# A change to a kernel

A Trainium2 kernel in raw Bass. Each change is traced through the code before it is run; then its result is given, and at the end why.

## The inputs

From the reference program:

~~~python
D_MODEL = 1024
BATCH = 1
SEQ = 512
DEPTH = 1
LRU_WIDTH = D_MODEL // 2
LRU_BLOCKS = 8
LRU_BLOCK = LRU_WIDTH // LRU_BLOCKS
CONV_WIDTH = 4
LRU_C = 8.0
NSA_HEADS = 8
HEAD_DIM = 64
NSA_WIDTH = NSA_HEADS * HEAD_DIM
NSA_KV_HEADS = 2
NSA_GROUP = NSA_HEADS // NSA_KV_HEADS
KV_WIDTH = NSA_KV_HEADS * HEAD_DIM
N_BRANCH = 3
CMP_STRIDE = 16
CMP_BLOCK = 2 * CMP_STRIDE
CMP_HIDDEN = 256
SEL_BLOCK = 64
SEL_TOPK = 16
WINDOW = 512
Q_BLOCK = 128
SEL_Q_CHUNK = 16
MIX_WIDTH = LRU_WIDTH + NSA_WIDTH
IN_SPLITS = (LRU_WIDTH, LRU_WIDTH, NSA_WIDTH, KV_WIDTH, KV_WIDTH, KV_WIDTH, KV_WIDTH, KV_WIDTH, KV_WIDTH, N_BRANCH * NSA_HEADS, NSA_WIDTH)
IN_WIDTH = sum(IN_SPLITS)
ATTN_SCALE = HEAD_DIM ** -0.5
NEG_INF = -1e30
FORCE = 1e6
EPS = 1e-6
kernel_name = 'hymba_rglru_nsa_alibi_adaln_block'
~~~

The reference program's inputs, by name, type and shape:

~~~text
x: float32 [1, 512, 1024]
c: float32 [1, 1024]
w_ada: float32 [1, 1024, 3072]
b_ada: float32 [1, 3072]
norm_g: float32 [1, 1024]
w_in: float32 [1, 1024, 2840]
conv_w: float32 [1, 4, 512]
conv_b: float32 [1, 512]
w_rg_a: float32 [1, 8, 64, 64]
b_rg_a: float32 [1, 512]
w_rg_x: float32 [1, 8, 64, 64]
b_rg_x: float32 [1, 512]
lru_lambda: float32 [1, 512]
cmp_pos_k: float32 [1, 32, 64]
cmp_w1_k: float32 [1, 2048, 256]
cmp_w2_k: float32 [1, 256, 64]
cmp_pos_v: float32 [1, 32, 64]
cmp_w1_v: float32 [1, 2048, 256]
cmp_w2_v: float32 [1, 256, 64]
g_q: float32 [1, 64]
g_k_cmp: float32 [1, 64]
g_k_slc: float32 [1, 64]
g_k_win: float32 [1, 64]
g_out_lru: float32 [1, 512]
g_out_nsa: float32 [1, 512]
w_out: float32 [1, 1024, 1024]
~~~

## The kernel

This version passes the check below. Parts that the changes do not touch are left out, as marked.

~~~python
import concourse.bass as bass
from concourse import mybir
ALU = mybir.AluOpType
ACT = mybir.ActivationFunctionType
AX = mybir.AxisListType
F32 = mybir.dt.float32
F32R = mybir.dt.float32r
I32 = mybir.dt.int32
P = 128
S = 512
D = 1024
T = S // P
KC = D // P
LRU = 512
CT = LRU // P
H = 8
KV = 2
G = H // KV
HD = 64
TAPS = 4
LRU_C = 8.0
CW = 32
NCMP = 31
MASKED = -1e30
EPS = 1e-6
SCALE = HD ** -0.5
# ... lines 27 to 31 left out
NG = 24
R_CW, R_CB, R_BA, R_BX, R_LAM, R_GL, R_GN, ROWS = 0, 4, 5, 6, 7, 8, 9, 10
Q_GQ, Q_GS, Q_GW, Q_GC, Q_POSK, Q_POSV, QROWS = 0, 1, 2, 3, 4, 20, 36
PIECES = ([("in", C_XLRU, 512, k) for k in (0, 4)] + [("in", C_KCMP, 256, 0)]
          + [("in", c, 512, k) for c in (C_KSLC, C_Q, C_ZNSA, C_ZLRU) for k in (0, 4)]
          + [("out", 512 * half, 512, ct) for ct in (0, 4) for half in (0, 1)])
# ... lines 38 to 44 stand in the diff
def build(nc, x, c, w_ada, b_ada, norm_g, w_in, conv_w, conv_b, w_rg_a, b_rg_a, w_rg_x, b_rg_x, lru_lambda,
          cmp_pos_k, cmp_w1_k, cmp_w2_k, cmp_pos_v, cmp_w1_v, cmp_w2_v, g_q, g_k_cmp, g_k_slc, g_k_win,
          g_out_lru, g_out_nsa, w_out, out):
    x, out = x[0], out[0]
# ... lines 49 to 64 left out
    w_hi = [sb(f"w_hi{n}", [P, 2048], r_hl + 16384 * n, F32R) for n in range(HL)]
    w_lo = [sb(f"w_lo{n}", [P, 2048], r_hl + 16384 * n + 8192, F32R) for n in range(HL)]
# ... lines 67 to 77 left out
    lru_c = sb("lru_c", [P, CT, S], r_x2)
# ... lines 79 to 84 left out
    k_st = sb("k_st", [P, 2, KV, 2, S], r_kt, F32R)
# ... lines 86 to 91 left out
    w24 = sb("w24", [P, KC, NG], r_qs + 4096)
    w24_hi = sb("w24_hi", [P, KC, NG], r_qs + 4864, F32R)
    w24_lo = sb("w24_lo", [P, KC, NG], r_qs + 5632, F32R)
    sc_sb = [sb(f"sc_sb{n}", [P, S], at) for n, at in enumerate((r_sb, r_sb + 2048, r_bc + 2048))]
    gacc = sb("gacc", [P, D], r_gb)
# ... lines 97 to 127 left out
    ident, ones = small("ident", [P, P]), small("ones", [P, P])
# ... lines 129 to 133 left out
    c_col, c_t, c_silu = start_small("c_col", [P, KC]), start_small("c_t", [P, KC]), small("c_silu", [P, KC])
# ... lines 135 to 137 left out
    hb, sp, n4sp, p4sp, gl_half = small("hb", [P, 2, CT]), small("sp", [P, CT]), small("n4sp", [P, CT]), small("p4sp", [P, CT]), small("gl_half", [P, CT])
# ... lines 139 to 147 left out
    ps = nc.alloc_psum_tensor("ps", [P, 8, 512], F32)
    names = {}
    def sem(name):
        names[name] = nc.alloc_semaphore(name)
        return names[name]
    rows_in, c_in, small_in, w24_in, bd_in, w2_in, bg_in, w1_in, xres_in, stored = [sem(n) for n in (
        "rows_in", "c_in", "small_in", "w24_in", "bd_in", "w2_in", "bg_in", "w1_in", "xres_in", "stored")]
# ... lines 155 to 170 stand in the diff
        "kc_ready", "vc_ready", "kv_sq", "k_sum", "q_sum", "kn_ready", "v_hi", "v_ready", "kt_mm", "k_hi", "k_lo", "k_ready", "q_sq",
        "qn_ready", "gate_mm", "gate_bc")]
    (bias_d, bias_h, bias_s, bias_ready, qt_mm, q_hi, q_st_ready, cs_mm, cs_sub, cs_biased, cp_ready, ct_mm, cpt_ready, cpv_mm, o_init,
     scores_done, biased, probs, pt_done, pt_hi_done, pt_lo_done, pv_done, o_scaled, o_added,
     zn_tanh, zn_ready, n_sq, y_ready, yt_mm, yn_hi_done, yn_ready, out_mm, out_gated, out_added, part_mm, part_ready, res_added,
     pchain, dchain, achain) = [sem(n) for n in (
# ... lines 177 to 179 left out
        "yn_ready", "out_mm", "out_gated", "out_added", "part_mm", "part_ready", "res_added", "pchain", "dchain", "achain")]
    def bank(b):
        return ps[:, b, :]
    def z_wait(eng, g):
        if g % T == T - 1:
            eng.wait_ge(piece_done, PZN + 2 * (g // T + 1))
        else:
            eng.wait_ge(z_done, (T - 1) * (g // T) + g % T + 1)
# ... lines 188 to 191 left out
    def item_wait(eng, it):
        n = ITEM_OF[it]
        eng.wait_ge(raw_in[n % RAW], 16 * (n // RAW + 1))
    def raw_of(it):
        return raw[ITEM_OF[it] % RAW]
# ... lines 197 to 200 left out
    def row_loads(sp):
        sp.dma_start(rows_a[R_CW:R_CW + TAPS, :], conv_w[0]).then_inc(rows_in, 16)
        for r, v in ((R_CB, conv_b), (R_BA, b_rg_a), (R_BX, b_rg_x), (R_LAM, lru_lambda), (R_GL, g_out_lru), (R_GN, g_out_nsa)):
            sp.dma_start(rows_a[r:r + 1, :], v).then_inc(rows_in, 16)
        for r, v in ((Q_GQ, g_q), (Q_GS, g_k_slc), (Q_GW, g_k_win), (Q_GC, g_k_cmp)):
            sp.dma_start(rows_b[r:r + 1, :].rearrange("o (e d) -> o e d", e=2),
                         v.unsqueeze(1).broadcast_to([1, 2, HD])).then_inc(rows_in, 16)
        for r, v in ((Q_POSK, cmp_pos_k), (Q_POSV, cmp_pos_v)):
            sp.dma_start(rows_b[r:r + 16, :], v[0].rearrange("(j e) d -> j (e d)", e=2)).then_inc(rows_in, 16)
    def small_loads(sp):
        sp.dma_start(w24[:], w_in.rearrange("(p k) n -> p k n", k=KC)[:, :, C_GATE:C_GATE + NG]).then_inc(w24_in, 16)
        for rep in range(2):
            sp.dma_start(w2k[:, :, rep * HD:rep * HD + HD], w2_dram[0].rearrange("(k p) n -> p k n", p=P)).then_inc(w2_in, 16)
        sp.dma_start(w2v[:], w2_dram[1].rearrange("(k p) n -> p k n", p=P)).then_inc(w2_in, 16)
        sp.wait_ge(pool_setup, 2)
        for m, w in enumerate((w_rg_a, w_rg_x)):
            for e in range(2):
                sp.dma_start(bd[e * HD:e * HD + HD, m, :, e * HD:e * HD + HD],
                              w[0].rearrange("(t e) i j -> e i t j", e=2)[e]).then_inc(bd_in, 16)
    def sync_program(sp):
# ... lines 221 to 226 stand in the diff
                src, dst = w_ada.rearrange("(p k) n -> p k n", k=KC)[:, p, 0:2048], slot[:]
            elif kind == "gate":
                src = w_ada.rearrange("(p k) n -> p k n", k=KC)[:, 2 * p:2 * p + 2, 2048:3072]
                dst = slot[:].rearrange("p (k n) -> p k n", k=2)
            else:
                side, c0, n_cols, k0 = PIECES[p]
                if side == "in":
                    src = w_in.rearrange("(p k) n -> p k n", k=KC)[:, k0:k0 + 2048 // n_cols, c0:c0 + n_cols]
                else:
                    src = w_out.rearrange("(k p) n -> p k n", p=P)[:, k0:k0 + 4, c0:c0 + n_cols]
                dst = wv(slot, p)
            sp.dma_start(dst, src).then_inc(raw_in[n % RAW], 16)
            if n == 0:
                for t in range(T):
# ... lines 241 to 248 stand in the diff
                sp.dma_start(w1[:], w1_dram[0].rearrange("(k p) n -> p k n", p=P)).then_inc(w1_in, 16)
            if (kind, p) == ("gate", 2):
                sp.wait_ge(hid_mm, 1)
                sp.dma_start(w1[:], w1_dram[1].rearrange("(k p) n -> p k n", p=P)).then_inc(w1_in, 16)
        sp.wait_ge(biased, UNITS)
        sp.dma_start(x_res[:], x.rearrange("(t p) n -> p t n", p=P)).then_inc(xres_in, 16)
        for n in range(2 * T):
            half, t = n // T, n % T
            sp.wait_ge(out_added, n + 1)
            sp.dma_start(out[t * P:(t + 1) * P, half * 512:half * 512 + 512], part[:, n, :]).then_inc(stored, 16)
        sp.wait_ge(stored, 16 * 2 * T)
    def pool_program(g):
        gp = nc.gpsimd
        gp.memset(ident[:], 0.0).then_inc(pchain, 1)
        g.wait_ge(pchain, 1)
        gp.affine_select(out=ident[:], in_=ident[:], compare_op=ALU.not_equal, fill=1.0, base=0,
                         pattern=[[-1, P]], channel_multiplier=1).then_inc(pool_setup, 1)
        gp.memset(bd[:], 0.0).then_inc(pool_setup, 1)
        gp.memset(valid[:], 1.0).then_inc(pchain, 1)
        g.wait_ge(pchain, 2)
        gp.affine_select(out=valid[:], in_=valid[:], compare_op=ALU.is_ge, fill=0.0, base=-31,
                         pattern=[[0, 1]], channel_multiplier=1).then_inc(pool_setup, 1)
        def lo(p):
            g.wait_ge(hi_done, p + 1)
            item_wait(g, ("w", p))
            gp.tensor_tensor(w_lo[p % HL][:], raw_of(("w", p))[:], w_hi[p % HL][:].bitcast(F32),
# ... lines 275 to 295 stand in the diff
        gp.iota(bias_c[:, 0, :], pattern=[[16, CW]], base=31, channel_multiplier=-1,
                allow_small_or_imprecise_dtypes=True).then_inc(bias_d, 1)
        gp.memset(mask_c[:], 0.0).then_inc(bias_d, 1)
        g.wait_ge(bias_s, 2)
        g.wait_ge(bias_d, 3)
        gp.affine_select(out=bias[:, :, S - P:S], in_=bias[:, :, S - P:S], compare_op=ALU.is_ge, fill=MASKED, base=0,
                         pattern=[[0, H], [-1, P]], channel_multiplier=1).then_inc(bias_ready, 1)
        gp.affine_select(out=mask_c[:], in_=mask_c[:], compare_op=ALU.is_ge, fill=MASKED, base=-31,
                         pattern=[[P, T], [-16, CW]], channel_multiplier=1).then_inc(bias_ready, 1)
        def o_add(grp):
            i, b, kv = grp // 4, grp % 4 // 2, grp % 2
            g.wait_ge(o_scaled, grp + 1)
            o = qn[:, i, kv * 256:kv * 256 + 256].rearrange("p (g d) -> p g d", g=G)
            if grp % 4 == 0:
                g.wait_ge(o_init, i + 1)
            n = pool_n[0]
            gp.tensor_tensor(o, o, xo[grp % 2][:, :, 0:HD], ALU.add).then_inc(pchain, 1)
            pool_n[0] += 1
# ... lines 314 to 325 stand in the diff
            g.wait_ge(part_ready, n + 1)
            gp.tensor_tensor(part[:, n, :], part[:, n, :], x_res[:, t, half * 512:half * 512 + 512], ALU.add).then_inc(res_added, 1)
    def act_program(act):
        sc = nc.scalar
        act.dma_start(c_col[:], c[0].rearrange("(p k) -> p k", k=KC)).then_inc(c_in, 16)
        act.dma_start(b_mod[:], b_ada[0, 0:2048].rearrange("(s p k) -> p s k", s=2, k=KC)).then_inc(small_in, 16)
        act.dma_start(ng_col[:], norm_g[0].rearrange("(p k) -> p k", k=KC)).then_inc(small_in, 16)
        def hi(p):
            item_wait(act, ("w", p))
            if p - HL >= PO:
                act.wait_ge(part_mm, T * (p - HL - PO + 1))
            elif p >= HL:
                act.wait_ge(piece_done, p - HL + 1)
            sc.activation(w_hi[p % HL][:], raw_of(("w", p))[:], ACT.Copy).then_inc(hi_done, 1)
        act.wait_ge(c_in, 16)
        sc.activation(c_t[:], c_col[:], ACT.Tanh, scale=0.5).then_inc(c_tanh, 1)
        for t in range(T):
            act.wait_ge(x_in[t], 16)
            if t >= 1:
                act.wait_ge(ssx_ready, t)
            sc.activation(junk[:], xn[:, t, :], ACT.Square, accum_out=ss_x[:, t:t + 1]).then_inc(ssx_ready, 1)
# ... lines 347 to 366 stand in the diff
            sc.activation(lru_x[:, ct, 3:S + 3], bank(ct), ACT.Copy).then_inc(lru_x_ready, 1)
        hi(3)
        act.wait_ge(g24_done, 1)
        sc.activation(g24_t[:], ps[0:NG, 7, :], ACT.Tanh, scale=0.5).then_inc(g24_tanh, 1)
        hi(4)
        def gelu_act(w):
            hid = bank((6, 0)[w])[:, 0:4 * CW].rearrange("p (m n) -> p m n", m=2)
            act.wait_ge(hid_mm, w + 1)
            sc.activation(gl_q[:, :, 0:2 * NCMP], hid[:, :, 0:2 * NCMP], ACT.Square).then_inc(gl_sq, 1)
# ... lines 376 to 386 stand in the diff
            row = bank(t).rearrange("p (b s n) -> p b s n", b=2, s=2)
            if t >= 2:
                act.wait_ge(k_sum, t - 1)
            sc.activation(sq[t % 2][:, 0:256].rearrange("p (b n) -> p b n", b=2), row[:, :, 0, :], ACT.Square).then_inc(kv_sq, 1)
            for b in range(2):
                sc.activation(v_hl[:, b, :, t, 0:HD], row[:, b, 1, :].rearrange("p (k d) -> p k d", k=KV), ACT.Copy).then_inc(v_hi, 1)
        hi(6)
        for ct in range(CT):
            for m in range(2):
                act.wait_ge(rg_mm, 2 * ct + m + 1)
                dst = (lru_c, lru_d)[m]
                sc.activation(dst[:, ct, :], bank(m), ACT.Tanh, scale=0.5, bias=hb[:, m, ct:ct + 1]).then_inc(rg_tanh, 1)
        for b in range(2):
            act.wait_ge(kt_mm, b + 1)
            for kv in range(KV):
                a = kv * HD
                sc.activation(k_st[a:a + HD, b, kv, 0, :], ps[a:a + HD, 2 + b, :], ACT.Identity,
                              scale=gk[a:a + HD, b:b + 1]).then_inc(k_hi, 1)
        hi(7)
        gelu_act(1)
        act.wait_ge(ix_ready, 1)
        act.wait_ge(rg_tanh, 2 * CT)
        for ct in range(CT):
            sc.activation(lru_d[:, ct, :], lru_c[:, ct, :], ACT.Exp, scale=n4sp[:, ct:ct + 1], bias=n4sp[:, ct:ct + 1]).then_inc(a_ready, 1)
# ... lines 411 to 452 left out
        def z_lru(ct):
            z_wait(act, T + ct)
            act.wait_ge(one_less_a2, 1)
            if ct >= 2:
                act.wait_ge(yl_full, ct - 1)
            sc.activation(lru_x[:, 1 + ct % 2, 0:S], bank(ct % 2), ACT.Tanh, scale=0.5).then_inc(zl_tanh, 1)
        def yl_hi_part(ct):
            act.wait_ge(yl_full, ct + 1)
            act.wait_ge(lru_ss, 1)
            sc.activation(yl_hi[:, ct, :], lru_h[:, ct, :], ACT.Copy).then_inc(yl_hi_ready, 1)
        def z_nsa(t):
            z_wait(act, t)
            act.wait_ge(lru_h_ready, CT)
            sc.activation(z_silu[:, t, :], bank(t % 2), ACT.Tanh, scale=0.5).then_inc(zn_tanh, 1)
        def o_squares(t):
# ... lines 468 to 470 left out
            sc.activation(pt_sq[:], qn[:, t, :], ACT.Square, accum_out=ss_n[:, t:t + 1]).then_inc(n_sq, 1)
        def yn_hi_part(t):
            act.wait_ge(yt_mm, t + 1)
            for ct in range(CT):
                sc.activation(yn_hi[:, ct, t * P:(t + 1) * P], bank(6)[:, ct * P:(ct + 1) * P], ACT.Identity,
# ... lines 476 to 494 stand in the diff
            if u in ZN_AT:
# ... lines 496 to 508 stand in the diff
        v = nc.vector
        n_link = [0]
        def link(ins):
            n_link[0] += 1
            ins.then_inc(dchain, 1)
            dve.wait_ge(dchain, n_link[0])
        def rsqrt(dst, src, tmp):
            link(v.tensor_scalar(tmp.bitcast(I32), src.bitcast(I32), 1, None, ALU.logical_shift_right))
            link(v.tensor_scalar(dst.bitcast(I32), tmp.bitcast(I32), -1.0, MAGIC, ALU.mult, ALU.add))
            for _ in range(3):
                link(v.tensor_tensor(tmp, dst, dst, ALU.mult))
                link(v.scalar_tensor_tensor(out=tmp, in0=tmp, scalar=-0.5, in1=src, op0=ALU.mult, op1=ALU.mult))
                link(v.scalar_tensor_tensor(out=dst, in0=tmp, scalar=1.5, in1=dst, op0=ALU.add, op1=ALU.mult))
        link(v.memset(ones[:], 1.0))
# ... lines 523 to 525 left out
        link(v.scalar_tensor_tensor(out=c_silu[:], in0=c_t[:], scalar=1.0, in1=c_col[:], op0=ALU.add, op1=ALU.mult))
        v.tensor_scalar(c_silu[:], c_silu[:], 0.5, None, ALU.mult).then_inc(c_ready, 1)
        def ada_acc(k):
            item_wait(dve, ("ada", k))
            r = raw_of(("ada", k))
            if k == 0:
                dve.wait_ge(c_ready, 1)
                v.tensor_scalar(macc[:], r[:], c_silu[:, k:k + 1], None, ALU.mult).then_inc(ada_used, 1)
            else:
                dve.wait_ge(ada_used, k)
                v.scalar_tensor_tensor(out=macc[:], in0=r[:], scalar=c_silu[:, k:k + 1], in1=macc[:], op0=ALU.mult,
                                       op1=ALU.add).then_inc(ada_used, 1)
        ada_acc(0)
        dve.wait_ge(ssx_ready, T)
        link(v.tensor_scalar(ss_x[:], ss_x[:], 1.0 / D, EPS, ALU.mult, ALU.add))
# ... lines 541 to 545 left out
        v.tensor_copy(cols_a[:].rearrange("p c r -> p (c r)"), bank(5)[:, 0:CT * ROWS]).then_inc(dchain, 1)
        n_link[0] += 1
        link(v.tensor_copy(cols_b[:], bank(5)[:, CT * ROWS:CT * ROWS + QROWS]))
        lam = cols_a[:, :, R_LAM]
# ... lines 550 to 555 stand in the diff
        v.scalar_tensor_tensor(out=s1[:], in0=mod[:, 1, :], scalar=1.0, in1=ng_col[:], op0=ALU.add, op1=ALU.mult).then_inc(s1_ready, 1)
        dve.wait_ge(s1_ready, 1)
        dve.wait_ge(xt_ready, 2 * T)
        def h_lo_part(k):
            dve.wait_ge(h_hi_ready, k + 1)
            v.tensor_tensor(h_lo[:, k, :], h_f[:, k, :], h_hi[:, k, :].bitcast(F32), ALU.subtract).then_inc(h_ready, 1)
        for k in range(KC):
            v.tensor_scalar(h_f[:, k, :], xT[:, k, :], s1[:, k:k + 1], mod[:, 0, k:k + 1], ALU.mult, ALU.add).then_inc(h_full, 1)
            dve.wait_ge(h_full, k + 1)
            h_lo_part(k)
        dve.wait_ge(h_ready, KC)
        dve.wait_ge(lam_exp, 1)
        link(v.tensor_scalar(lam_s[:], lam_e[:], 2.0, None, ALU.add))
# ... lines 569 to 571 left out
        link(v.tensor_scalar(sp[:], lam_2[:], 1.0 / 15, None, ALU.mult))
        for odd in (13, 11, 9, 7, 5, 3):
            link(v.scalar_tensor_tensor(out=sp[:], in0=sp[:], scalar=1.0 / odd, in1=lam_2[:], op0=ALU.add, op1=ALU.mult))
        link(v.scalar_tensor_tensor(out=sp[:], in0=sp[:], scalar=1.0, in1=lam_s[:], op0=ALU.add, op1=ALU.mult))
        link(v.tensor_scalar(lam_2[:], lam, -1.0, 0.0, ALU.mult, ALU.max))
        link(v.scalar_tensor_tensor(out=sp[:], in0=sp[:], scalar=2.0, in1=lam_2[:], op0=ALU.mult, op1=ALU.add))
        link(v.tensor_scalar(p4sp[:], sp[:], LRU_C / 2, None, ALU.mult))
        link(v.tensor_scalar(n4sp[:], sp[:], -LRU_C / 2, None, ALU.mult))
        for m, r in enumerate((R_BA, R_BX)):
# ... lines 581 to 583 left out
        for b, r in enumerate((Q_GS, Q_GW, Q_GC)):
            ins = v.scalar_tensor_tensor(out=gk[:, b:b + 1], in0=cols_b[:, Q_GQ:Q_GQ + 1], scalar=SCALE,
                                         in1=cols_b[:, r:r + 1], op0=ALU.mult, op1=ALU.mult)
            if b == 2:
                ins.then_inc(cols_ready, 1)
            else:
# ... lines 590 to 598 stand in the diff
                ins = v.scalar_tensor_tensor(out=lru_h[:, ct, :], in0=lru_x[:, ct, i:i + S],
                                             scalar=cols_a[:, ct, R_CW + i:R_CW + i + 1], in1=lru_h[:, ct, :],
                                             op0=ALU.mult, op1=ALU.add)
                if i == TAPS - 1:
                    ins.then_inc(xc_ready, 1)
                else:
                    link(ins)
        def cmp_stack(w):
            dve.wait_ge(piece_done, PC + 1)
            for kv in range(KV):
                for par in range(2):
                    for var in range(2):
                        src = ps[kv * HD:kv * HD + HD, 4 + w, :].rearrange("p (c j e) -> p e j c", j=8, e=2)[:, par]
                        q0 = (Q_POSK, Q_POSV)[w] + 8 * var
                        pos = cols_b[par * HD:par * HD + HD, q0:q0 + 8].unsqueeze(2).broadcast_to([HD, 8, CW])
                        ins = v.tensor_tensor(cmp_x[w][par * HD:par * HD + HD, var, :, kv, :], src, pos, ALU.add)
                        ins.then_inc(cx_ready, 1)
        cmp_stack(0)
        cmp_stack(1)
# ... lines 618 to 638 stand in the diff
            q = gl_q[:, :, 0:2 * NCMP]
            dve.wait_ge(gl_sq, w + 1)
            link(v.tensor_scalar(q, q, GELU_B, 1.0, ALU.mult, ALU.add))
            v.tensor_tensor(q, hid, q, ALU.mult).then_inc(gl_poly, 1)
            dve.wait_ge(gl_tanh, w + 1)
            if w == 0:
                o, i0, i1 = gl_g[:, :, 0:2 * NCMP], q, hid
                v.scalar_tensor_tensor(out=o, in0=i0, scalar=1.0, in1=i1, op0=ALU.add, op1=ALU.mult).then_inc(gl_ready, 1)
            else:
                link(v.memset(gl_g[:], 0.0))
                for m in range(2):
                    o = gl_g[:, m, :].rearrange("p (k n) -> p k n", k=KV)[:, :, 0:NCMP]
                    i0 = gl_q[:, m, 0:2 * NCMP].rearrange("p (k n) -> p k n", k=KV)
                    i1 = hid[:, m, :].rearrange("p (k n) -> p k n", k=KV)
                    ins = v.scalar_tensor_tensor(out=o, in0=i0, scalar=1.0, in1=i1, op0=ALU.add, op1=ALU.mult)
                    if m == 0:
                        link(ins)
                    else:
                        ins.then_inc(gl_ready, 1)
# ... lines 658 to 706 left out
        for ct in range(CT):
# ... lines 708 to 771 left out
        def out_factor(grp):
            i, b, kv = grp // 4, grp % 4 // 2, grp % 2
# ... lines 774 to 790 left out
        def z_lru(ct):
            dve.wait_ge(zl_tanh, ct + 1)
            dve.wait_ge(lru_sq, 1)
            tz = lru_x[:, 1 + ct % 2, 0:S]
            link(v.scalar_tensor_tensor(out=tz, in0=tz, scalar=1.0, in1=bank(ct % 2), op0=ALU.add, op1=ALU.mult))
            v.scalar_tensor_tensor(out=lru_h[:, ct, :], in0=tz, scalar=gl_half[:, ct:ct + 1], in1=lru_h[:, ct, :],
                                   op0=ALU.mult, op1=ALU.mult).then_inc(yl_full, 1)
        def yl_lo_dve(ct):
            dve.wait_ge(yl_hi_ready, ct + 1)
            v.tensor_tensor(yl_lo[:, ct, :], lru_h[:, ct, :], yl_hi[:, ct, :].bitcast(F32), ALU.subtract).then_inc(yl_ready, 1)
        def z_nsa(t):
            dve.wait_ge(zn_tanh, t + 1)
            v.scalar_tensor_tensor(out=z_silu[:, t, :], in0=z_silu[:, t, :], scalar=1.0, in1=bank(t % 2), op0=ALU.add,
                                   op1=ALU.mult).then_inc(zn_ready, 1)
# ... lines 805 to 814 left out
        def yn_lo_part(t):
            dve.wait_ge(yn_hi_done, CT * (t + 1))
            for ct in range(CT):
                v.scalar_tensor_tensor(out=yn_lo[:, ct, t * P:(t + 1) * P], in0=bank(6)[:, ct * P:(ct + 1) * P],
                                       scalar=gn_half[:, ct:ct + 1], in1=yn_hi[:, ct, t * P:(t + 1) * P].bitcast(F32),
                                       op0=ALU.mult, op1=ALU.subtract).then_inc(yn_ready, 1)
        for u in range(UNITS + 4):
# ... lines 822 to 830 left out
            if u == 5:
                dve.wait_ge(lru_ss, 1)
                v.tensor_scalar(ss_l[:], bank(6)[:, 0:T], 1.0 / LRU, EPS, ALU.mult, ALU.add).then_inc(ssl_ready, 1)
            if u == RSL_AT:
# ... lines 835 to 860 stand in the diff
        link(v.tensor_scalar(ss_n[:], ss_n[:], 1.0 / S, EPS, ALU.mult, ALU.add))
        rsqrt(rs_n[:], ss_n[:], nt1[:, 0:T])
        for n in range(2 * T):
            half, t = n // T, n % T
# ... lines 865 to 871 left out
            v.tensor_tensor(part[:, n, :], part[:, n, :], tail[n % 2][:], ALU.add).then_inc(out_added, 1)
    def pe_program(pe):
        mm = nc.tensor.matmul
        tr = nc.tensor.transpose
        pe.wait_ge(rows_in, 16 * 13)
        pe.wait_ge(pool_setup, 1)
        for ct in range(CT):
# ... lines 879 to 885 stand in the diff
                pe.wait_ge(xt_ready, n - 3)
            for q in range(4):
                k = 4 * j + q
                last = tr(bank(n % 4)[:, q * P:(q + 1) * P], xn[:, t, k:D:KC], ident[:])
            last.then_inc(xt_psum, 1)
        pe.wait_ge(ada_used, KC)
        for j in range(2 * KC):
            s, kk = j // KC, j % KC
# ... lines 894 to 899 stand in the diff
            a_hi, a_lo = acts
            j = cols
            dst = bank(b)
# ... lines 903 to 907 left out
            for n, (l, r) in enumerate(pairs):
                ins = mm(dst, l, r, start=(first and n == 0), stop=(last and n == 2))
            return ins
        def group_step(p0, j, banks, weights_still, n_tiles=4, n_k=4):
            k, b = j // n_tiles, j % n_tiles
            p, kk = p0 + k // n_k, k % n_k
            if j % (n_tiles * n_k) == 0:
                piece_in(p)
            ins = triple(p, kk, banks[b], k, (h_hi[:, k, :], h_lo[:, k, :]), b, k == 0, k == KC - 1, weights_still)
            if j % (n_tiles * n_k) == n_tiles * n_k - 1:
                ins.then_inc(piece_done, 1)
        for j in range(32):
            if j % 4 == 0:
                pe.wait_ge(h_ready, j // 4 + 1)
            group_step(PX, j, (0, 1, 2, 3), True)
        pe.wait_ge(w24_ready, 1)
        for k in range(KC):
            for n, (a, w) in enumerate(((h_lo, w24_hi), (h_hi, w24_lo), (h_hi, w24_hi))):
                last = mm(ps[0:NG, 7, :], w[:, k, :], a[:, k, :], start=(k == 0 and n == 0), stop=(k == KC - 1 and n == 2))
# ... lines 927 to 930 left out
        for t in range(T):
            last = tr(bank(7)[:, t * NG:(t + 1) * NG], g24_t[:, t * P:(t + 1) * P], ident[0:NG, 0:NG])
# ... lines 933 to 938 left out
        def cmp_hidden(w, b):
            pe.wait_ge(w1_in, 16 * (w + 1))
            pe.wait_ge(cx_ready, 8 * (w + 1))
            for m in range(2):
                for j in range(16):
                    var, j8 = j // 8, j % 8
                    last = mm(bank(b)[:, m * 2 * CW:m * 2 * CW + 2 * NCMP], w1[:, j, m * P:(m + 1) * P],
# ... lines 946 to 952 left out
        for m in range(2):
            last = mm(bank(6)[:, 0:2 * NCMP], w2k[:, m, :], gl_g[:, m, 0:2 * NCMP], start=(m == 0), stop=(m == 1))
# ... lines 955 to 968 left out
        for ct in range(CT):
            for m in range(2):
                if ct >= 1:
                    pe.wait_ge(rg_tanh, 2 * ct + m - 1)
                mm(bank(m), bd[:, m, ct, :], lru_h[:, ct, :], start=True, stop=True).then_inc(rg_mm, 1)
            if ct == 0:
                for b in range(2):
                    for t in range(T):
                        pe.wait_ge(kn_ready, 2 * (t + 1))
                        last = tr(bank(2 + b)[:, t * P:(t + 1) * P], kn[:, t, b * P:(b + 1) * P], ident[:])
                    last.then_inc(kt_mm, 1)
        pe.wait_ge(rg_tanh, 2 * CT)
        cmp_hidden(1, 0)
        for j in range(16, 32):
            group_step(PQ, j, (4, 5, 6, 7), False)
        def value_weights():
            pe.wait_ge(gl_ready, 2)
            pe.wait_ge(k_lo, 2 * KV)
            for g in range(G):
                for kv in range(KV):
                    for m in range(2):
                        last = mm(ps[g * CW:(g + 1) * CW, 3, kv * HD:(kv + 1) * HD], gl_g[:, m, kv * CW:(kv + 1) * CW],
# ... lines 991 to 1001 stand in the diff
            if i >= 1:
                pe.wait_ge(o_init, i)
            if i == 1:
                pe.wait_ge(ssl_ready, 1)
            for a in range(H // 2):
                last = tr(bank(6)[:, a * P:(a + 1) * P], qn[:, i, a * P:(a + 1) * P], ident[:])
            last.then_inc(qt_mm, 1)
        def cmp_scores(i):
            pe.wait_ge(q_st_ready, 2 * (i + 1))
            pe.wait_ge(kc_ready, 1)
            for h in range(H):
                for part in range(2):
                    last = mm(bank(6)[:, h * CW:(h + 1) * CW], q_st[i % 2][:, h, :], kc_st[:, part, h // G, :],
                              start=(part == 0), stop=(part == 1))
            last.then_inc(cs_mm, 1)
        def cmp_turn(i):
            pe.wait_ge(cp_ready, i + 1)
            for kv in range(KV):
                last = tr(bank(6)[:, kv * P:(kv + 1) * P], c_s[:, kv * G:(kv + 1) * G, :].rearrange("p g n -> p (g n)"), ident[:])
            last.then_inc(ct_mm, 1)
        def cmp_values(i):
            pe.wait_ge(cpt_ready, i + 1)
            pe.wait_ge(vc_ready, 2 * G)
            for kv in range(KV):
                last = mm(bank(6)[:, kv * 256:(kv + 1) * 256], c_pt[:, kv, :], v_blk[:, kv, :], start=True, stop=True)
            last.then_inc(cpv_mm, 1)
        def scores(u):
# ... lines 1029 to 1035 stand in the diff
                pe.wait_ge(biased, u - 1)
            pe.wait_ge(q_st_ready, 2 * (i + 1))
            for part in range(2):
                last = mm(score_bank(u)[:, 0:n], q_st[i % 2][:, h, :], k_st[:, b, h // G, part, 0:n], start=(part == 0), stop=(part == 1))
            last.then_inc(scores_done, 1)
        def turn(u):
# ... lines 1042 to 1046 left out
            for kt in range(u // (2 * H) + 1):
                last = tr(turned_bank(u)[:, kt * P:(kt + 1) * P], sc_sb[u % 3][:, kt * P:(kt + 1) * P], ident[:])
            last.then_inc(pt_done, 1)
        def values(u):
# ... lines 1051 to 1054 left out
            for kt in range(i + 1):
                for n, part in enumerate((pt_lo, pt_hi)):
                    last = mm(bank(7)[:, h % G * P:(h % G + 1) * P], part[u % 2][:, kt * P:(kt + 1) * P],
                              v_hl[:, b, h // G, kt, :], start=(kt == 0 and n == 0), stop=(kt == i and n == 1))
            last.then_inc(pv_done, 1)
        def filler(j):
# ... lines 1061 to 1064 left out
            if g < 2 * T:
# ... lines 1066 to 1077 left out
                ins = triple(p, k % 4, t % 2, k, (h_hi[:, k, :], h_lo[:, k, :]), t, k == 0, k == KC - 1, g >= T)
# ... lines 1079 to 1082 left out
            else:
# ... lines 1084 to 1092 left out
                ins = triple(PO + half, kk, n % 2, kk, (yl_hi[:, kk, :], yl_lo[:, kk, :]), t, kk == 0, kk == CT - 1, False)
                if kk == CT - 1:
                    ins.then_inc(part_mm, 1)
        def y_turn(t):
            pe.wait_ge(y_ready, t + 1)
            if t >= 1:
                pe.wait_ge(yn_ready, CT * t)
            else:
                pe.wait_ge(o_init, T)
            for ct in range(CT):
                last = tr(bank(6)[:, ct * P:(ct + 1) * P], z_silu[:, t, ct * P:(ct + 1) * P], ident[:])
            last.then_inc(yt_mm, 1)
        def attention_step(u):
            i, r = u // (2 * H), u % (2 * H)
            if u < UNITS:
                scores(u)
            if u >= 4:
                values(u - 4)
            for j in FILL_OF.get(u, ()):
# ... lines 1112 to 1123 stand in the diff
                if r == 12:
                    cmp_turn(i + 1)
                if r == 14:
                    cmp_values(i + 1)
        for j in range(4):
            filler(j)
        pe.wait_ge(gate_used, 4)
        pe.wait_ge(k_lo, KV)
        for half in range(2):
            mm(bank(2 - half), ones[:], gacc[:, half * 512:half * 512 + 512], start=True, stop=True).then_inc(gate_mm, 1)
# ... lines 1134 to 1146 left out
        for n in range(2 * T):
# ... lines 1148 to 1151 left out
            if n == 2:
                pe.wait_ge(biased, UNITS)
                pe.wait_ge(pt_lo_done, UNITS)
                y_turn(T - 1)
# ... lines 1156 to 1160 left out
            for kk in range(CT):
                ins = triple(p, kk, OUT_BANKS[n], kk, (yn_hi[:, kk, :], yn_lo[:, kk, :]), t, kk == 0, kk == CT - 1, False)
            ins.then_inc(out_mm, 1)
    FILL0 = 16
    FILL_OF = {}
    for g, start in zip(range(2, 2 * T), (3, 9, 18, 24, 30, 36)):
        for k in range(KC):
            FILL_OF.setdefault(start + k * 2 // 3, []).append(g * KC + k)
# ... lines 1169 to 1179 stand in the diff
    with nc.Block() as block:
        block.sync(sync_program)
        block.gpsimd(pool_program)
        block.scalar(act_program)
# ... lines 1184 to 1207 left out
~~~

## The check

Each version is built for the chip and then run in the instruction-level simulator with its race detector on. The run must end, and the outputs must be finite and agree with the reference within bounds. A version can fail by a data race, a semaphore race, a deadlock, NaN or inf, wrong values, a read of memory that it has not written, or a refusal by the build. The simulator fills memory that was never written with NaN and refuses most reads of bytes that still belong to an earlier tile. The race detector takes semaphore waits and drains, with what follows from them, as order. Queue order serves between TensorE's matmuls and transposes, except in the row-tile case below; on another engine it does not order a compute instruction's write after an earlier compute instruction's read, whatever the distance. It also counts as data races, when nothing orders them, two engines on one PSUM bank and 32-partition quadrant, reads included; two matmuls from different row tiles of one tiling mode into one bank and quadrant; and two Pool instructions in which different Q7 cores both read or both write the same 16 partitions, the cores being counted from each operand's start partition. A wait on an engine's compute instruction covers its earlier compute instructions. Most reads of SBUF or PSUM bytes last written under another tensor's name are refused, padding included.

## Change 1, to the kernel above

~~~diff
--- before.py
+++ after.py
@@ -38,7 +38,7 @@
 NP = len(PIECES)
 PX, PC, PKV, PQ, PZN, PZL, PO = 0, 2, 3, 5, 7, 9, 11
 RAW, HL = 3, 2
-ITEMS = ([("ada", k) for k in range(6)] + [("w", 0)] + [("ada", k) for k in range(6, KC)]
+ITEMS = ([("ada", k) for k in range(4)] + [("w", 0)] + [("ada", k) for k in range(4, KC)]
          + [("w", p) for p in range(1, 4)] + [("gate", 0), ("w", 4), ("gate", 1), ("w", 5), ("gate", 2), ("w", 6), ("gate", 3)]
          + [("w", p) for p in range(7, NP)])
 ITEM_OF = {it: n for n, it in enumerate(ITEMS)}
@@ -155,16 +155,16 @@
     x_in = [sem(f"x_in{t}") for t in range(T)]
     raw_in = [sem(f"raw_in{n}") for n in range(RAW)]
     (pool_setup, dve_setup, c_tanh, c_ready, cols_done, cols_ready, ssx_ready, rsx_ready, xn_ready, xt_psum, xt_ready,
-     ada_used, ada_mm, gacc_ready, s1_ready, h_full, h_hi_ready, h_ready, hi_done, lo_done, piece_done, z_done, gate_used) = [sem(n) for n in (
+     ada_used, ada_mm, gacc_ready, s1_ready, h_full, h_hi_ready, h_ready, hi_done, lo_first, lo_done, piece_done, z_done, gate_used) = [sem(n) for n in (
         "pool_setup", "dve_setup", "c_tanh", "c_ready", "cols_done", "cols_ready", "ssx_ready", "rsx_ready", "xn_ready", "xt_psum",
-        "xt_ready", "ada_used", "ada_mm", "gacc_ready", "s1_ready", "h_full", "h_hi_ready", "h_ready", "hi_done", "lo_done", "piece_done",
+        "xt_ready", "ada_used", "ada_mm", "gacc_ready", "s1_ready", "h_full", "h_hi_ready", "h_ready", "hi_done", "lo_first", "lo_done", "piece_done",
         "z_done", "gate_used")]
     (w24_hi_ready, w24_ready, g24_done, g24_tanh, g24_turned, gates_ready, lam_exp, lam_ready, lru_x_ready, xc_ready, rg_mm,
-     rg_tanh, ix_ready, a_ready, one_less_a2, sqrt_ready, lru_h_ready, lru_sq, lru_ss, ssl_ready, rsl_ready,
+     rg_tanh, ix_ready, a_ready, one_less_a2, sqrt_ready, lru_h_ready, lru_sq, lru_sum, lru_ss, ssl_ready, rsl_ready,
      zl_tanh, yl_full, yl_hi_ready, yl_ready) = [sem(n) for n in (
         "w24_hi_ready", "w24_ready", "g24_done", "g24_tanh", "g24_turned", "gates_ready", "lam_exp", "lam_ready", "lru_x_ready",
         "xc_ready", "rg_mm", "rg_tanh", "ix_ready", "a_ready", "one_less_a2", "sqrt_ready", "lru_h_ready", "lru_sq",
-        "lru_ss", "ssl_ready", "rsl_ready", "zl_tanh", "yl_full", "yl_hi_ready", "yl_ready")]
+        "lru_sum", "lru_ss", "ssl_ready", "rsl_ready", "zl_tanh", "yl_full", "yl_hi_ready", "yl_ready")]
     (cx_ready, hid_mm, gl_sq, gl_poly, gl_tanh, gl_ready, cw2_mm, kc_sq, kc_ss, kc_full, kc_hi, kc_ready, vc_ready,
      kv_sq, k_sum, q_sum, kn_ready, v_hi, v_ready, kt_mm, k_hi, k_lo, k_ready, q_sq, qn_ready, gate_mm, gate_bc) = [sem(n) for n in (
         "cx_ready", "hid_mm", "gl_sq", "gl_poly", "gl_tanh", "gl_ready", "cw2_mm", "kc_sq", "kc_ss", "kc_full", "kc_hi",
@@ -221,6 +221,8 @@
         for n, (kind, p) in enumerate(ITEMS):
             if n >= RAW:
                 k0, p0 = ITEMS[n - RAW]
+                if (k0, p0) == ("w", 0):
+                    sp.wait_ge(lo_first, 1)
                 sp.wait_ge({"ada": ada_used, "gate": gate_used, "w": lo_done}[k0], p0 + 1)
             slot = raw[n % RAW]
             if kind == "ada":
@@ -241,8 +243,14 @@
                     sp.dma_start(xn[:, t, :], x[t * P:(t + 1) * P, :]).then_inc(x_in[t], 16)
             if n == RAW - 1:
                 row_loads(sp)
-            if (kind, p) == ("ada", 5):
+            if (kind, p) == ("w", 1):
                 small_loads(sp)
+            if (kind, p) == ("w", 8):
+                for b in range(2):
+                    for kv in range(KV):
+                        a, o = kv * HD, (1 - kv) * HD
+                        sp.wait_ge(k_lo, 2 * b + kv + 1)
+                        sp.dma_start(k_st[o:o + HD, b, kv].bitcast(F32), k_st[a:a + HD, b, kv].bitcast(F32)).then_inc(k_ready, 16)
             if (kind, p) == ("w", 2):
                 sp.wait_ge(gacc_ready, 1)
                 sp.dma_start(gacc[0:1, :], b_ada[0:1, 2048:3072]).then_inc(bg_in, 16)
@@ -275,21 +283,15 @@
                              ALU.subtract).then_inc(lo_done, 1)
         g.wait_ge(lam_ready, 1)
         gp.memset(gacc[:], 0.0).then_inc(gacc_ready, 1)
+        g.wait_ge(hi_done, 1)
+        item_wait(g, ("w", 0))
+        gp.tensor_tensor(w_lo[0][:, 0:1024], raw_of(("w", 0))[:, 0:1024], w_hi[0][:, 0:1024].bitcast(F32),
+                         ALU.subtract).then_inc(lo_done, 1)
+        lo(1)
         g.wait_ge(w24_hi_ready, 1)
         gp.tensor_tensor(w24_lo[:], w24[:], w24_hi[:].bitcast(F32), ALU.subtract).then_inc(w24_ready, 1)
-        for p in range(PQ + 2):
+        for p in range(2, PQ + 3):
             lo(p)
-        g.wait_ge(lo_done, 7)
-        for b in range(2):
-            for kv in range(KV):
-                a, o = kv * HD, (1 - kv) * HD
-                for hl, done in enumerate((k_hi, k_lo)):
-                    g.wait_ge(done, 2 * b + kv + 1)
-                    if b + kv + hl > 0:
-                        g.wait_ge(k_ready, 4 * b + 2 * kv + hl)
-                    gp.tensor_copy(k_st[o:o + HD, b, kv, hl, :], k_st[a:a + HD, b, kv, hl, :]).then_inc(k_ready, 1)
-        g.wait_ge(k_ready, 8)
-        lo(7)
         g.wait_ge(hid_mm, 2)
         gp.iota(bias[:, 0, :], pattern=[[1, S]], base=-(S - P), channel_multiplier=-1,
                 allow_small_or_imprecise_dtypes=True).then_inc(bias_d, 1)
@@ -314,12 +316,15 @@
             g.wait_ge(pchain, pool_n[0])
             gp.tensor_tensor(o, o, xo[grp % 2][:, :, HD:P], ALU.add).then_inc(o_added, 1)
             g.wait_ge(o_added, grp + 1)
+        g.wait_ge(lru_sq, 1)
+        gp.tensor_tensor(lru_c[:, 0:2, :], lru_c[:, 0:2, :], lru_c[:, 2:4, :], ALU.add).then_inc(lru_sum, 1)
+        g.wait_ge(lru_sum, 1)
+        gp.tensor_tensor(lru_c[:, 0, :], lru_c[:, 0, :], lru_c[:, 1, :], ALU.add).then_inc(lru_sum, 1)
         pool_n = [2]
         for grp in range(4 * T):
             if grp in LO_AT:
                 lo(LO_AT[grp])
             o_add(grp)
-        lo(14)
         g.wait_ge(xres_in, 16)
         for n in range(2 * T):
             half, t = n // T, n % T
@@ -347,20 +352,20 @@
         act.wait_ge(rsx_ready, 1)
         for t in range(T):
             sc.activation(xn[:, t, :], xn[:, t, :], ACT.Copy, scale=rs_x[:, t:t + 1]).then_inc(xn_ready, 1)
-        act.wait_ge(w24_in, 16)
-        sc.activation(w24_hi[:], w24[:], ACT.Copy).then_inc(w24_hi_ready, 1)
         act.wait_ge(lam_ready, 1)
         sc.activation(lam_e[:], lam_abs[:], ACT.Exp, scale=-1.0).then_inc(lam_exp, 1)
+        hi(0)
         for n in range(2 * T):
             t, j = n // 2, n % 2
             act.wait_ge(xt_psum, n + 1)
             sc.activation(xT[:, 4 * j:4 * j + 4, t * P:(t + 1) * P],
                           bank(n % 4).rearrange("p (k n) -> p k n", k=4), ACT.Copy).then_inc(xt_ready, 1)
-        hi(0)
-        hi(1)
         act.wait_ge(s1_ready, 1)
         for k in range(KC):
             sc.activation(h_hi[:, k, :], xT[:, k, :], ACT.Identity, scale=s1[:, k:k + 1], bias=mod[:, 0, k:k + 1]).then_inc(h_hi_ready, 1)
+        hi(1)
+        act.wait_ge(w24_in, 16)
+        sc.activation(w24_hi[:], w24[:], ACT.Copy).then_inc(w24_hi_ready, 1)
         hi(2)
         act.wait_ge(piece_done, PX + 2)
         for ct in range(CT):
@@ -376,11 +381,11 @@
             act.wait_ge(gl_poly, w + 1)
             sc.activation(gl_q[:, :, 0:2 * NCMP], gl_q[:, :, 0:2 * NCMP], ACT.Tanh, scale=GELU_A).then_inc(gl_tanh, 1)
         gelu_act(0)
+        hi(5)
         act.wait_ge(cw2_mm, 1)
         sc.activation(gl_t[:, 0:2 * NCMP], bank(6)[:, 0:2 * NCMP], ACT.Square, scale=0.5).then_inc(kc_sq, 1)
         act.wait_ge(kc_full, 1)
         sc.activation(kc_st[:, 0, :, 0:NCMP], gl_t[:, 0:2 * NCMP].rearrange("p (k n) -> p k n", k=KV), ACT.Copy).then_inc(kc_hi, 1)
-        hi(5)
         act.wait_ge(piece_done, PKV + 2)
         act.wait_ge(g24_turned, 1)
         for t in range(T):
@@ -476,19 +481,19 @@
                               scale=gn_half[:, ct:ct + 1]).then_inc(yn_hi_done, 1)
         for u in range(UNITS + 2):
             i, r = u // (2 * H), u % (2 * H)
-            if u in HI_AT:
-                hi(HI_AT[u])
             if u >= 2:
                 pt_hi_part(u - 2)
             if u < UNITS:
                 prob(u)
+            if u in HI_AT:
+                hi(HI_AT[u])
             if u == 2:
                 act.wait_ge(lru_h_ready, CT)
                 sc.activation(lru_c[:], lru_h[:], ACT.Square).then_inc(lru_sq, 1)
             if i + 1 < T and u < UNITS:
                 if r == 7:
                     q_hi_part(i + 1)
-                if r == 10:
+                if r == 11:
                     cmp_exp(i + 1)
                 if r == 13:
                     cmp_pt(i + 1)
@@ -496,13 +501,12 @@
                 z_nsa(ZN_AT.index(u))
             if u in ZL_AT:
                 z_lru(ZL_AT.index(u))
-            if u - 1 in ZL_AT:
-                yl_hi_part(ZL_AT.index(u - 1))
+            if u - 2 in ZL_AT:
+                yl_hi_part(ZL_AT.index(u - 2))
             if u in SQ_AT:
                 o_squares(SQ_AT.index(u))
-            if u - 1 in Y_AT:
-                yn_hi_part(Y_AT.index(u - 1))
-        hi(14)
+            if u - 2 in Y_AT:
+                yn_hi_part(Y_AT.index(u - 2))
         yn_hi_part(T - 1)
         o_squares(T - 1)
     def dve_program(dve):
@@ -550,6 +554,11 @@
         v.scalar_tensor_tensor(out=lam_abs[:], in0=lam, scalar=-1.0, in1=lam, op0=ALU.mult, op1=ALU.max).then_inc(lam_ready, 1)
         for k in range(3, KC):
             ada_acc(k)
+            if k == 4:
+                dve.wait_ge(hi_done, 1)
+                item_wait(dve, ("w", 0))
+                v.tensor_tensor(w_lo[0][:, 1024:2048], raw_of(("w", 0))[:, 1024:2048], w_hi[0][:, 1024:2048].bitcast(F32),
+                                ALU.subtract).then_inc(lo_first, 1)
         dve.wait_ge(ada_mm, 1)
         dve.wait_ge(small_in, 32)
         link(v.tensor_tensor(mod[:], bank(4)[:, 0:2 * KC].rearrange("p (s k) -> p s k", s=2), b_mod[:], ALU.add))
@@ -590,9 +599,25 @@
                 link(ins)
         v.memset(lru_x[:, :, 0:3], 0.0).then_inc(dchain, 1)
         n_link[0] += 1
+        def gate_acc(n):
+            item_wait(dve, ("gate", n))
+            r = raw_of(("gate", n))[:].rearrange("p (k n) -> p k n", k=2)
+            for j in range(2):
+                k = 2 * n + j
+                if k == 0:
+                    dve.wait_ge(bg_in, 16)
+                ins = v.scalar_tensor_tensor(out=gacc[:], in0=r[:, j, :], scalar=c_silu[:, k:k + 1], in1=gacc[:],
+                                             op0=ALU.mult, op1=ALU.add)
+                if j == 0:
+                    link(ins)
+                else:
+                    ins.then_inc(gate_used, 1)
+            dve.wait_ge(gate_used, n + 1)
+        gate_acc(0)
         for ct in range(CT):
             dve.wait_ge(lru_x_ready, ct + 1)
-            dve.wait_ge(dchain, n_link[0])
+            if ct == 0:
+                dve.wait_ge(dchain, n_link[0])
             link(v.tensor_scalar(lru_h[:, ct, :], lru_x[:, ct, 0:S], cols_a[:, ct, R_CW:R_CW + 1],
                                  cols_a[:, ct, R_CB:R_CB + 1], ALU.mult, ALU.add))
             for i in range(1, TAPS):
@@ -618,21 +643,6 @@
         dve.wait_ge(g24_turned, 1)
         v.tensor_scalar(gates[:], bank(7)[:, 0:T * NG].rearrange("p (t n) -> p t n", t=T), 0.5, 0.5, ALU.mult,
                         ALU.add).then_inc(gates_ready, 1)
-        def gate_acc(n):
-            item_wait(dve, ("gate", n))
-            r = raw_of(("gate", n))[:].rearrange("p (k n) -> p k n", k=2)
-            for j in range(2):
-                k = 2 * n + j
-                if k == 0:
-                    dve.wait_ge(bg_in, 16)
-                ins = v.scalar_tensor_tensor(out=gacc[:], in0=r[:, j, :], scalar=c_silu[:, k:k + 1], in1=gacc[:],
-                                             op0=ALU.mult, op1=ALU.add)
-                if j == 0:
-                    link(ins)
-                else:
-                    ins.then_inc(gate_used, 1)
-            dve.wait_ge(gate_used, n + 1)
-        gate_acc(0)
         gate_acc(1)
         def gelu_dve(w):
             hid = bank((6, 0)[w])[:, 0:4 * CW].rearrange("p (m n) -> p m n", m=2)[:, :, 0:2 * NCMP]
@@ -835,26 +845,26 @@
                 dve.wait_ge(ssl_ready, 1)
                 rsqrt(rs_l[:], ss_l[:], nt1[:, 0:T])
             if i + 1 < T and u < UNITS:
-                if r == 7:
+                if r == 8:
                     q_lo_part(i + 1)
-                if r == 9:
+                if r == 10:
                     cmp_soft(i + 1)
-                if r == 11:
+                if r == 12:
                     cmp_factor(i + 1)
                 if r == 15:
                     cmp_out(i + 1)
-            if u in ZN_AT:
-                z_nsa(ZN_AT.index(u))
-            if u in ZL_AT:
-                z_lru(ZL_AT.index(u))
+            if u - 1 in ZN_AT:
+                z_nsa(ZN_AT.index(u - 1))
             if u - 1 in ZL_AT:
-                yl_lo_dve(ZL_AT.index(u - 1))
+                z_lru(ZL_AT.index(u - 1))
+            if u - 3 in ZL_AT:
+                yl_lo_dve(ZL_AT.index(u - 3))
             if u in PART_AT:
                 part_out(PART_AT.index(u))
             if u in Y_AT:
                 y_rows(Y_AT.index(u))
-            if u - 1 in Y_AT:
-                yn_lo_part(Y_AT.index(u - 1))
+            if u - 3 in Y_AT:
+                yn_lo_part(Y_AT.index(u - 3))
         y_rows(T - 1)
         yn_lo_part(T - 1)
         dve.wait_ge(n_sq, T)
@@ -879,7 +889,7 @@
             tr(bank(5)[:, ct * ROWS:(ct + 1) * ROWS], rows_a[:, ct * P:(ct + 1) * P], ident[0:ROWS, 0:ROWS])
         tr(bank(5)[:, CT * ROWS:CT * ROWS + QROWS], rows_b[:], ident[0:QROWS, 0:QROWS]).then_inc(cols_done, 1)
         for n in range(2 * T):
-            pe.wait_ge(ada_used, 4 if n < 5 else 7)
+            pe.wait_ge(ada_used, 6)
             t, j = n // 2, n % 2
             pe.wait_ge(xn_ready, t + 1)
             if n >= 4:
@@ -894,6 +904,8 @@
             last = mm(bank(4)[:, j:j + 1], macc[:, s * D + kk:(s + 1) * D:KC], ones[:, 0:1], start=True, stop=True)
         last.then_inc(ada_mm, 1)
         def piece_in(p):
+            if p == 0:
+                pe.wait_ge(lo_first, 1)
             pe.wait_ge(lo_done, p + 1)
         def triple(p, kk, b, k, acts, cols, first, last, weights_still, rows=None):
             wh, wl = wv(w_hi[p % HL], p)[:, kk, :], wv(w_lo[p % HL], p)[:, kk, :]
@@ -991,11 +1003,10 @@
                                   w2v[:, m, :], start=(m == 0), stop=(m == 1))
             last.then_inc(cw2_mm, 1)
         def lru_squares():
-            pe.wait_ge(lru_sq, 1)
+            pe.wait_ge(lru_sum, 2)
             pe.wait_ge(o_init, 1)
             for t in range(T):
-                for ct in range(CT):
-                    last = mm(bank(6)[:, t:t + 1], lru_c[:, ct, t * P:(t + 1) * P], ones[:, 0:1], start=(ct == 0), stop=(ct == CT - 1))
+                last = mm(bank(6)[:, t:t + 1], lru_c[:, 0, t * P:(t + 1) * P], ones[:, 0:1], start=True, stop=True)
             last.then_inc(lru_ss, 1)
         def q_turn(i):
             pe.wait_ge(qn_ready, 3)
@@ -1029,7 +1040,8 @@
             i, b, h = u // (2 * H), u % (2 * H) // H, u % H
             n = (i + 1) * P
             if u == 0:
-                pe.wait_ge(k_ready, 8)
+                pe.wait_ge(k_lo, 2 * KV)
+                pe.wait_ge(k_ready, 16 * 2 * KV)
                 pe.wait_ge(gate_bc, 2)
                 pe.wait_ge(qn_ready, T)
             if u >= 2:
@@ -1112,12 +1124,12 @@
                 filler(j)
             if 2 <= u < UNITS + 2:
                 turn(u - 2)
-            if u == 3:
+            if u == 4:
                 lru_squares()
-            if u in Y_AT:
-                y_turn(Y_AT.index(u))
+            if u - 1 in Y_AT:
+                y_turn(Y_AT.index(u - 1))
             if i + 1 < T and u < UNITS:
-                if r == 7:
+                if r == 6:
                     q_turn(i + 1)
                 if r == 9:
                     cmp_scores(i + 1)
@@ -1169,11 +1181,11 @@
     for n in range(2 * T):
         for kk in range(CT):
             FILL_OF.setdefault(46 + 2 * n + kk // 2, []).append(2 * T * KC + n * CT + kk)
-    ZN_AT, ZL_AT, PART_AT = [1, 2, 9, 15], [24, 30, 36, 42], [48 + 2 * n for n in range(2 * T)]
-    HI_AT = {12: 9, 15: 10, 39: 11, 42: 12, 54: 13}
-    LO_AT = {2: 9, 3: 10, 9: 11, 10: 12, 13: 13}
+    ZN_AT, ZL_AT, PART_AT = [0, 1, 8, 14], [23, 29, 35, 41], [48 + 2 * n for n in range(2 * T)]
+    HI_AT = {12: 9, 15: 10, 39: 11, 42: 12, 54: 13, 62: 14}
+    LO_AT = {2: 9, 3: 10, 9: 11, 10: 12, 13: 13, 15: 14}
     RSL_AT = 44
-    SQ_AT, Y_AT = [28, 44, 59], [51, 54, 60]
+    SQ_AT, Y_AT = [28, 44, 60], [49, 53, 60]
     OUT_BANKS = [0, 1, 2, 3, 4, 5, 6, 7]
     tail = [sb(f"tail{n}", [P, S], r_sb + 2048 * n) for n in range(2)]
     pt_sq = sb("pt_sq", [P, S], r_x1)
~~~

### Trace

1. Hunks in order.
- `ITEMS`: `("w", 0)` moves from n=6 to n=4, so the raw slots shift.
- New semaphores `lo_first`, `lru_sum`.
- SP: a `lo_first` wait; `small_loads` moves behind w1; four SBUF-to-SBUF DMAs on `k_st` behind w8, 16 each on `k_ready`.
- Pool: half of `w_lo[0]`, `lo(1)`, `w24_lo`, `lo(2..7)`; the `k_st` copies go.
- Pool: two adds on `lru_c`; `lo(14)` enters `LO_AT`.
- ACT: `hi(0)` and `hi(5)` earlier, `hi(1)` and `w24_hi` later; loop offsets; `hi(14)` enters `HI_AT`.
- DVE: other half of `w_lo[0]`; `gate_acc(0)` earlier; `dchain` wait only at ct 0; loop offsets.
- PE: `ada_used` 6; `lo_first`; `lru_squares` on bank 6; `k_lo` 4 and `k_ready` 64; `q_turn`, `y_turn` offsets.
- Schedule tables.

2. Raw ring. The order is ada0-3 (n 0-3), w0 (4), ada4-7 (5-8), w1-3 (9-11), gate0 (12), w4, gate1, w5 (15), gate2, w6 (17), gate3, w7 (19), w8 (20). Slot 1 holds w0 and is refilled at n=7, behind `lo_first` 1 and `lo_done` 1. Its readers are ACT, Pool and DVE; the last two wait `hi_done` 1, so ACT's read is covered too. Is there a cycle? `lo_first` follows `ada_acc(4)`, whose load (n=5) needs only `ada_used` 3. `hi(0)` follows `lam_ready`, raised before `ada_acc(3)`. PE's `ada_used` 6 needs n=6, which needs `ada_used` 4. None of these waits on n=7.

3. `w_lo[0]`. Pool writes columns 0:1024 and DVE 1024:2048, which are disjoint. `piece_in(0)` waits `lo_first` 1 and `lo_done` 1. The Pool half still counts one, so `lo_done` reaches p+1 at piece p. `lo(2)` rewrites the slot behind `hi_done` 3, itself behind `piece_done` 1. No printed line makes `lo(8)`; its producer is left out and the diff does not touch it. The addresses of `xn` and `r_hl` are left out, so the earlier `hi(0)` cannot be tested for overlap.

4. `small_loads` at n=9 waits `pool_setup` 2, raised at the start. ACT waits `w24_in` 16, Pool `w24_hi_ready`, PE `w24_ready`. ACT runs `hi(1)`, `w24_hi`, `hi(2)`, and Pool consumes in the same order.

5. `gate_acc(0)`. Gate0 (n=12) needs `lo_done` 2, n=11 needs `ada_used` 8, and `bg_in` is issued at n=10. `hi(1)` needs `s1_ready`, which DVE raised earlier, so DVE does not block its own input. The memset of `lru_x[:, :, 0:3]` adds one to `n_link`, and the `link` inside `gate_acc` waits one higher, which covers it. For ct 1 to 3 the writes go to another `lru_h[:, ct]`; the dropped wait guarded nothing more.

6. `hi(5)` needs n=15 (`gate_used` 1, now early) and `piece_done` 4. Does piece 3 depend on `kc_sq`, which now follows? The PE lines that place piece 3 are left out; no printed line makes that dependence.

7. `k_st` DMAs. For (b, kv) = (0,0), (0,1), (1,0), (1,1) SP waits `k_lo` 1, 2, 3, 4, and copies partitions a:a+64 to o:o+64, both parts, 1024 contiguous elements a row. The `k_hi` wait is gone. The producer of `k_lo` is left out; every printed lo part waits on its hi part and reads it. Destinations differ from all sources in partition range for the same (b, kv), and in columns otherwise. The only wait on `k_ready` is the full 64, so partial increments cannot meet it, and `k_lo` 4 covers the engine-written halves. SP reaches these after n=20 (`lo_done` 7); `k_hi` on ACT needs `kt_mm`, nothing from w9 onward.
Is the operand legal? The Trainium skill, "DMA: Bandwidth & Descriptors", states that a float32r destination always casts and that casts need the GpSimd queue. Both sides carry `.bitcast(F32)`, so no cast is asked and SP may issue it. The bytes were already written as F32R and are copied under the name `k_st`. Whether the build accepts a float32-typed DMA as writer of a float32r matmul operand, the Trainium skill does not say; that stays open.

8. Waits removed from Pool: `lo_done` 7, `k_hi`, `k_lo`, `k_ready`. The `k_ready` waits separated copies starting at partitions 0 and 64. The remaining neighbours, `lo(6)`, `lo(7)` and the `iota`, all start at partition 0, so the cores agree. `lo(7)` keeps `hi_done` 8, and the `iota` keeps `hid_mm` 2.

9. `lru_c` sums. ACT squares at u=2 (`lru_sq`). Pool folds 2:4 into 0:2, waits `lru_sum` 1, then folds 1 into 0. Both `bias_ready` increments precede this block, so `prob(0..2)` is not held. PE at u=4 waits `lru_sum` 2 and `o_init` 1 and writes four single matmuls to bank 6 columns 0-3; nothing accumulates, so each `start=True` is harmless. The total over 512 channels is kept. DVE reads at u=5, `q_turn(1)` at u=6 waits `ssl_ready`, and `yl_hi_part` keeps `lru_ss`.

10. Compressed branch, by r: PE 6, ACT 7, DVE 8, PE 9, DVE 10, ACT 11, DVE 12, PE `cmp_turn` at the end of 12, ACT 13, PE 14, DVE 15. PE has issued `scores(12)` and `turn(10)` before it waits `cp_ready`, so the same-step pair at 12 can resolve. `q_turn(i)` keeps `o_init` i for bank 6.

11. Z groups. `k * 2 // 3` runs 0 to 4, so g2 spans u 3-7, g3 9-13, g4 18-22, g5 24-28, g6 30-34, g7 36-40. ACT reads at 8, 14, 23, 29, 35, 41, one step after each end; DVE follows at 9, 15, 24, 30, 36, 42, behind `zn_tanh` or `zl_tanh`. Bank 0 is rewritten at 3, 18, 30 after DVE reads at 1, 9, 24; bank 1 at 9, 24, 36 after 2, 15, 30. `yl_hi` falls at 25 to 43, `yl_lo` at 26 to 44, ahead of the part fillers at 46. g0 and g1 are not in `FILL_OF`, which fits `FILL0 = 16`; their placement is partly left out.

12. `hi(9)` at 12 needs `piece_done` 8 (g3, k=3, u=11). `hi(11)` at 39 needs 10 (u=38). `hi(13)` at 54 needs `part_mm` 4 (u=53). `hi(14)` at 62 needs `part_mm` 8: n=7 ends at 46+14+1 = 61. `lo(14)` stands before `o_add(15)` and after `o_add(14)`, which needs `values(59)` at PE u=63; `hi(14)` needs neither add.

13. Y chain with UNITS 64. t=0: DVE 49, PE 50 (`o_init` 4 from u=47), ACT 51, DVE 52. t=1: 53, 54 (`yn_ready` 4 from 52), 55, 56. t=2: 60, 61, 62, 63, all inside the loops. DVE reads bank 6 only behind `yn_hi_done` CT·(t+1). `o_squares(2)` at 60 follows `prob(60)`, and ACT's tail order shows `y_rows` needs no `n_sq`.

14. Weighing. No printed line gives a race, a cycle or a wrong sum. The riskiest new access is the `k_st` DMA: `sp.wait_ge(k_lo, 2 * b + kv + 1)` orders its read, and `pe.wait_ge(k_ready, 16 * 2 * KV)` orders its use. The open points rank as follows: a build refusal over the float32 view of the float32r tensor, met first if it exists; then an address overlap under the earlier `hi(0)` or Y chain; then the placing of `hi(5)`. Each rests on unseen lines or builder behaviour, so the version is expected to pass, with modest confidence.

Verdict before the run: it passes the check (chance of passing: 52 in 100).

### Result

The version failed with a data race.

~~~text
RaceCondition: Single-core race (core 0)
READ(xT_66) without proper synchronization with prior op WRITE(xT_66) which is Activation instruction #19, but this READ is only synchronized with Activation instructions through #18.
Prior Instruction I-483 : ACT Activation wait:S[xt_psum]>=5 out=[dt.float32@xT_66_set+256:[[4096, 128], [512, 4], [1, 128]]] in=[dt.float32@ps_set:[[4096, 128], [1, 512]], 0, 1, 0] func=ActivationFunctionType.Copy  update:S[xt_ready]++1
Current Instruction I-491 : ACT Activation wait:S[s1_ready]>=1 out=[dt.float32r@h_hi_56_set:[[4096, 128], [1, 512]]] in=[dt.float32@xT_66_set:[[4096, 128], [1, 512]], dt.float32@mod_128_set:[[16, 128], [1, 1]], dt.float32@s1_129_set:[[8, 128], [1, 1]], 0] func=ActivationFunctionType.Identity  update:S[h_hi_ready]++1
Prior Instruction Traceback:
  File 
~~~

## Trying a fix

The message names an ACT read of `xT` for `h_hi[:, 0, :]` (I-491) against ACT's own `xT` copy with `xt_psum` >= 5, which is n=4 (I-483, Activation #19). Order reaches only #18, n=3: PE waits `xt_ready` n-3, at most 4, and `s1_ready` follows PE's `ada_mm`. Copies n=4 to 7 are uncovered. The traceback is cut. Before the change, `hi(1)` stood between copies and reads; its load n=9 waited `lo_done` 1, `lo(0)` waited `hi_done` 1, and `hi(0)` followed the copies, so `item_wait` covered all eight. Moving `hi(0)` before the copies and `hi(1)` behind the reads set the fault off. A repair can supply a completion wait on all 2 * T copies before the first read. `xt_ready` counts exactly those; a wait beside `s1_ready` keeps the new order. No other printed ACT read relied on the moved pair.

~~~diff
--- before.py
+++ after.py
@@ -361,4 +361,5 @@
             sc.activation(xT[:, 4 * j:4 * j + 4, t * P:(t + 1) * P],
                           bank(n % 4).rearrange("p (k n) -> p k n", k=4), ACT.Copy).then_inc(xt_ready, 1)
+        act.wait_ge(xt_ready, 2 * T)
         act.wait_ge(s1_ready, 1)
         for k in range(KC):
~~~

`xt_ready` reaches 8 only when all eight ACT copies have completed, so every `h_hi` read is ordered. All increments precede the wait in ACT's queue and PE's transposes do not need `h_hi`, so no cycle arises. The run got past the build and the transposes, which speaks against a refusal of the `k_st` DMA and an overlap of `w_hi[0]` with `xn`. A later fault may still be hidden: the shifted loop offsets, `hi(5)` and the bias tables after the removed Pool waits rest partly on left-out lines. Chance of passing: 72 in 100.

The patched version passed the check.

The run confirms the cause and the order restored by `act.wait_ge(xt_ready, 2 * T)`; it was not run on a chip. The patch cures the fault. The wait covers all eight copies, while `h_hi` for k=0 needs only the even ones, up to n=6; the possible overlap with copy n=7 is given up, and no part of the change is. The forecast's doubts about offsets, `hi(5)` and bias tables did not come true in this check.

## Why change 1 failed

The rule is the check's: on ACT, queue order does not make an earlier write visible to a later read; a semaphore chain that covers the write, or an explicit drain, must stand between them. Before the change the chain ran through the load of w1 and `item_wait`.

Harm on a chip is unsettled. The Trainium skill, "VectorE: DVE Perf Modes", measures stale same-engine reads between consecutive operations. Here at least one other ACT instruction lies between each writer and its reader (copy n=7 before `h_hi` k=0, and `h_hi` 0 to 3 between copy n=7 and `h_hi` k=4). The page reports that one intervening DVE operation removed the stale read between DVE operations; whether an intervening ACT instruction does the same is left open here.

The trace in hindsight. Step 1 noted "`hi(0)` and `hi(5)` earlier, `hi(1)` and `w24_hi` later", but no step visited the two ACT loops that the move left adjacent. Step 2 tested the moved `hi(0)` for slot reuse and cycles, and step 4 read the order from `hi(1)` onward. Step 8 listed waits removed from Pool only, not the order that left with `hi(1)`. The trace assumed that moving the `hi` calls took no order away from their old neighbours.

The printed code showed it: DVE waits `dve.wait_ge(xt_ready, 2 * T)` before reading `xT`, and ACT had no such line. Step 14's "No printed line gives a race" is therefore false.

Its open points were not faults that the check reports: the patched version keeps the `k_st` DMAs, the early `hi(0)` and `hi(5)`, and the Y chain.

To carry over. When a call that contains a wait is moved out from between two blocks on one engine, or an instruction whose completion such a wait relies on is moved ahead of the first block, check whether the later block reads or overwrites what the earlier wrote, or overwrites what it read. Then follow each remaining wait back to the last instruction of the earlier block that it really covers.
